# A change to a kernel

A Trainium2 kernel in Tile for eight cores. Each change is traced through the code before it is run; then its result is given, and at the end why.

## The inputs

From the reference program:

~~~python
D_MODEL = 1024
BATCH = 1
SEQ = 1024
DEPTH = 1
MIX_WIDTH = D_MODEL
POOL_WIDTH = MIX_WIDTH // 2
POOL_WINDOWS = (2, 4, 8, 16)
N_POOL_GROUPS = len(POOL_WINDOWS)
POOL_GROUP = POOL_WIDTH // N_POOL_GROUPS
NA_WIDTH = MIX_WIDTH - POOL_WIDTH
NA_HEAD_DIM = 64
NA_HEADS = NA_WIDTH // NA_HEAD_DIM
GRID_W = 64
WIN_ROWS = 8
WIN_COLS = 16
COL_BLOCK = 16
COL_BAND = 2 * WIN_COLS
N_COL_BLOCKS = GRID_W // COL_BLOCK
D_FF = 4 * D_MODEL
IN_WIDTH = POOL_WIDTH + 3 * NA_WIDTH
EPS = 1e-6
kernel_name = "hybrid_pool_neighbourhood_attn_block"
_drawn_inputs = setup_float32
def setup_float32(seed: int = 0) -> dict:
    key = jax.random.key(0)
    ks = jax.random.split(key, 12)
    f32 = jnp.float32
    x = jax.random.normal(ks[0], (BATCH, SEQ, D_MODEL), f32)
    norm_mix_g = 1.0 + 0.02 * jax.random.normal(ks[1], (DEPTH, D_MODEL), f32)
    w_in = jax.random.normal(ks[2], (DEPTH, D_MODEL, IN_WIDTH), f32) * D_MODEL ** -0.5
    w_pool = jax.random.normal(ks[3], (DEPTH, N_POOL_GROUPS, POOL_GROUP, POOL_GROUP), f32) * POOL_GROUP ** -0.5
    pool_scale = 1.0 + 0.1 * jax.random.normal(ks[4], (DEPTH, POOL_WIDTH), f32)
    rpb = 0.5 * jax.random.normal(ks[5], (DEPTH, NA_HEADS, 2 * WIN_ROWS - 1, 2 * WIN_COLS - 1), f32)
    w_out = jax.random.normal(ks[6], (DEPTH, MIX_WIDTH, D_MODEL), f32) * MIX_WIDTH ** -0.5
    norm_mlp_g = 1.0 + 0.02 * jax.random.normal(ks[7], (DEPTH, D_MODEL), f32)
    w_up = jax.random.normal(ks[8], (DEPTH, D_MODEL, D_FF), f32) * D_MODEL ** -0.5
    w_down = jax.random.normal(ks[9], (DEPTH, D_FF, D_MODEL), f32) * D_FF ** -0.5
    final_g = 1.0 + 0.02 * jax.random.normal(ks[10], (D_MODEL,), f32)
    return {"x": x, "norm_mix_g": norm_mix_g, "w_in": w_in, "w_pool": w_pool,
            "pool_scale": pool_scale, "rpb": rpb, "w_out": w_out,
            "norm_mlp_g": norm_mlp_g, "w_up": w_up, "w_down": w_down,
            "final_g": final_g}
def setup_float32(seed=0):
    import zlib
    import numpy as np
    out = dict(_drawn_inputs(seed))
    spreads = {}
    factors = {'norm_mix_g': 4.407, 'norm_mlp_g': 3.445, 'final_g': 2.916}
    for name, (base, spread) in spreads.items():
        noise = np.random.default_rng([zlib.crc32(name.encode()), seed]).standard_normal(out[name].shape)
        drawn = base * np.exp(spread * noise) if base else spread * noise
        out[name] = __import__('jax').numpy.asarray(drawn.astype(out[name].dtype))
    for name, factor in factors.items():
        out[name] = (out[name] * factor).astype(out[name].dtype)
    return out
def setup_inputs():
    return {k: jnp.asarray(v).astype(jnp.bfloat16) for k, v in setup_float32(0).items()}
~~~

## The kernel

This version passes the check below.

~~~python
import numpy as np
import ml_dtypes
import concourse.bass as bass
from concourse import mybir
from concourse.libnrt import PhysicalAddress, get_dma_mask_from_physical, logical_to_physical_core_id
ALL = ("core_a", "core_b", "hbm")
WINDOWS = (2, 4, 8, 16)
NEG = -1e30
EPS = 1e-6
BAND = ((0, 24), (8, 32), (24, 32), (40, 24))
STAGES = ((0, 32), (32, 32), (64, 32), (96, 32))
def input_shard_spec():
    return {"x": (None, ALL, None), "rpb": (None, ALL, None, None),
            "w_up": (None, None, "hbm"), "w_down": (None, "hbm", None)}
def pool_tables():
    T = 1024
    t = np.arange(T)
    tab = np.zeros((4, 128, 5, 128), np.float32)
    for g, w in enumerate(WINDOWS):
        lo = np.clip(t - w // 2, 0, T)
        hi = np.clip(t - w // 2 + w, 0, T)
        s = np.arange(T)[:, None]
        B = ((s >= lo[None]) & (s < hi[None])) / (hi - lo)[None].astype(np.float32)
        B = B - np.eye(T, dtype=np.float32)
        tab[g, :, 0] = B[0:128, 0:128]
        tab[g, :, 1] = B[128:256, 128:256]
        tab[g, :, 2] = B[896:1024, 896:1024]
        tab[g, :, 3] = B[128:256, 256:384]
        tab[g, :, 4] = B[256:384, 128:256]
    return tab.reshape(512, 640).astype(ml_dtypes.bfloat16)
def mask_table():
    q = np.zeros((64, 8, 8, 16), np.float32)
    k = np.zeros((64, 16, 64), np.float32)
    for j in range(8):
        hb, jb = j // 4, j % 4
        for r in range(8):
            for c in range(16):
                q[np.clip(16 * jb + 15 - c - 8, 0, 48), j, r, c] = 1
                q[49 + np.clip(8 * hb + 7 - r - 4, 0, 8), j, r, c] = 1
    for v in range(49):
        k[v] = np.where((np.arange(64) >= v) & (np.arange(64) < v + 16), 0.0, NEG)[None, :]
    for w in range(9):
        k[49 + w] = np.where((np.arange(16) >= w) & (np.arange(16) < w + 8), 0.0, NEG)[:, None]
    return np.concatenate([q.reshape(64, 1024), k.reshape(64, 1024)], 1).astype(ml_dtypes.bfloat16)
def const_table():
    e = np.eye(128, dtype=np.float32)
    z = np.zeros((128, 64), np.float32)
    c = [e, z]
    for b, w in BAND:
        c += [e.reshape(128, 2, 64)[:, :, b:b + w].reshape(128, 2 * w), z[:, 0:64 - 2 * w], z]
    p = np.arange(128)
    c += [(p[:, None] % m == p[None] % m).astype(np.float32) for m in sorted({m for _, m in STAGES})]
    return np.concatenate(c, 1).astype(ml_dtypes.bfloat16)
def kernel(tc, ins, outs):
    nc = tc.nc
    f32, bf, f32r = mybir.dt.float32, mybir.dt.bfloat16, mybir.dt.float32r
    AF, OP, AX, ET = mybir.ActivationFunctionType, mybir.AluOpType, mybir.AxisListType, mybir.EngineType
    GROUPS = [list(range(8))]
    PE, ACT, DVE, POOL, SP = nc.tensor, nc.scalar, nc.vector, nc.gpsimd, nc.sync
    def after(a, b):
        tc.add_manual_dep(
            a.ins, b.ins.name,
            mybir.DependencyInfo(mybir.DependencyClass.Sync, mybir.DependencyReason.DATA),
            reason="order")
    ctab = nc.inline_tensor(const_table(), name="ctab")
    ptab = nc.inline_tensor(pool_tables(), name="ptab")
    mtab = nc.inline_tensor(mask_table(), name="mtab")
    rpd = nc.dram_tensor("rpd", [24, 64], bf)
    pid = SP.partition_id()
    with tc.sbuf_pool(name="sb", bufs=1) as sb, tc.sbuf_pool(name="wk", bufs=2) as wk, \
            tc.psum_pool(name="ps", bufs=1, reuse_waits="tile") as pp, \
            tc.manual_schedule(engines={ET.PE, ET.Activation, ET.DVE, ET.Pool, ET.SP}):
        def tile(name, shape, dt=bf, tag=None):
            return sb.tile(shape, dt, name=name, tag=tag or name)
        def bank(tag, dt=f32):
            n = {"S": 3, "pt": 2, "ot": 2, "pl": 1}[tag]
            return pp.tile([128, 512 if dt == f32 else 1024], dt, name=f"{tag}b", tag=tag, bufs=n)
        hAt = tile("hAt", [128, 4, 8, 2, 128])
        Zp = tile("Zp", [64, 8, 128])
        Z = tile("Z", [128, 9, 128])
        hP = tile("hP", [128, 8, 128])
        pr = [tile(f"pr{n}", [128, 8 * m], f32) for n, (_, m) in enumerate(STAGES)]
        fa = [tile(f"fa{w}", [128, 4, 1024]) for w in range(2)]
        cm = tc.collective(replica_groups=GROUPS, sems=10 + 2 * len(STAGES),
                           shared_outs=[hAt[:], Zp[:], Z[0:64, 1:9], Z[64:128, 0:8], hP[:], *(t[:] for t in pr), fa[0][:], fa[1][:]])
        cc = cm.__enter__()
        x_sb = tile("x_sb", [128, 1024])
        gB = tile("gB", [128, 1024])
        ACT.dma_start(out=x_sb[:], in_=ins["x"][0])
        cst = tile("cst", [128, 704 + 128 * len({m for _, m in STAGES})])
        ACT.dma_start(out=cst[:, 0:128], in_=ctab[:, 0:128])
        ident = cst[:, 0:128]
        ACT.dma_start(out=gB[:], in_=ins["norm_mix_g"][:].partition_broadcast(128).rearrange("p a d -> p (a d)"))
        pad = tile("pad", [24, 64])
        mhalf = tile("mhalf", [128, 1], f32)
        qT = tile("qT", [128, 8, 128], f32r, "q4")
        kT = tile("kT", [128, 16, 64], f32r, "k4")
        vb = tile("vb", [128, 4, 4, 66])
        zero = tile("zero", [128, 384])
        DVE.memset(zero[:], 0.0)
        DVE.memset(pad[:], 0.0)
        DVE.memset(mhalf[:], -0.5)
        eps = tile("eps", [128, 1], f32)
        DVE.memset(eps[:], EPS)
        DVE.memset(vb[:, :, :, 64:66], 1.0)
        POOL.dma_start(out=pad[4:19, 16:47], in_=ins["rpb"][0, 0])
        gv = tile("gv", [12, 128])
        POOL.dma_start(out=gv[0:8, :], in_=ins["norm_mlp_g"][0].rearrange("(a p) -> a p", p=128))
        POOL.dma_start(out=gv[8:12, :], in_=ins["pool_scale"][0].rearrange("(a p) -> a p", p=128))
        win = ins["w_in"][0].rearrange("(a p) f -> p a f", p=128)
        wqk = tile("wqk", [128, 8, 128])
        wvu = tile("wvu", [128, 8, 128])
        SP.dma_start(out=wqk[:, :, 0:64], in_=win[:, :, bass.ds(pid * 64 + 512, 64)])
        SP.dma_start(out=wqk[:, :, 64:128], in_=win[:, :, bass.ds(pid * 64 + 1024, 64)])
        msk = tile("msk", [128, 2, 1024])
        SP.dma_start(out=wvu[:, :, 0:64], in_=win[:, :, bass.ds(pid * 64, 64)])
        SP.dma_start(out=wvu[:, :, 64:128], in_=win[:, :, bass.ds(pid * 64 + 1536, 64)])
        ss = tile("ss", [128, 3], f32)
        rstd = tile("rstd", [128, 1], f32)
        h = tile("h", [128, 1024])
        xg = tile("xg", [128, 512], f32)
        ACT.activation(h[:, 0:512], x_sb[:, 0:512], AF.Square, scale=1.0 / 32, accum_out=ss[:, 0:1])
        DVE.scalar_tensor_tensor(h[:, 512:1024], x_sb[:, 512:1024], 1.0 / 1024, x_sb[:, 512:1024], OP.mult, OP.mult,
                                 accum_out=ss[:, 1:2])
        DVE.scalar_tensor_tensor(ss[:, 2:3], ss[:, 0:1], EPS, ss[:, 1:2], OP.add, OP.add)
        POOL.tensor_tensor(rstd[:], ss[:, 2:3], mhalf[:], OP.pow)
        DVE.tensor_tensor(xg[:], x_sb[:, 512:1024], gB[:, 512:1024], OP.mult)
        for a in range(2):
            sl = slice(256 * a, 256 * a + 256)
            DVE.scalar_tensor_tensor(h[:, sl], x_sb[:, sl], rstd[:], gB[:, sl], OP.mult, OP.mult)
            ACT.activation(h[:, 512 + 256 * a:768 + 256 * a], xg[:, sl], AF.Copy, scale=rstd[:])
        def dummies(n, tag="pt"):
            warm = bank(tag)
            for _ in range(n):
                PE.matmul(warm[:, 0:384], zero[:, 0:128], zero[:], start=True, stop=True)
        g = tile("g", [128, 12], f32)
        hT = tile("hT", [128, 4, 2, 128])
        dummies(14, "pl")
        PIECES = (0, 2, 1, 3)
        for n, i in enumerate(PIECES):
            hps = bank(("S", "S", "S", "pt")[n], bf)[:, 0:256].rearrange("p (a t) -> p a t", a=2)
            for a in range(2):
                PE.transpose(hps[:, a, :], h[:, (2 * i + a) * 128:(2 * i + a + 1) * 128], ident)
            (DVE.tensor_copy if n % 2 else ACT.copy)(hT[:, i], hps)
        dummies(16, "pl")
        gp = bank("pt", bf)
        PE.transpose(gp[:, 0:12], gv[:], ident[0:12, 0:12])
        DVE.tensor_copy(g[:], gp[:, 0:12])
        CHUNKS = ((0, 0, 1), (0, 1, 2), (2, 0, 2), (1, 0, 2), (3, 0, 2))
        for n, (i, a0, a1) in enumerate(CHUNKS):
            inc = cc.remote_dma_broadcast_einops(hAt[:, i, :, a0:a1], hT[:, i, a0:a1], remote_sem=cc.sems[n],
                                                 repeat="R p a t -> S p R a t")
            if n == 1:
                trig = cc.last_trigger
        for n, (i, a0, a1) in enumerate(CHUNKS):
            cc.wait_inc(cc.sems[n], inc, acquire=[hAt[:, i, :, a0:a1]])
        SP.dma_start(out=rpd[:, :], in_=pad[:])
        after(SP.dma_start(out=msk[64:128], in_=mtab[:, :].rearrange("p (s a) -> p s a", s=2)), trig)
        POOL.tensor_copy(qT[64:128].rearrange("p a t -> p (a t)"), msk[64:128, 0])
        DVE.tensor_copy(kT[64:128].rearrange("p a t -> p (a t)"), msk[64:128, 1])
        U = tile("U", [128, 16, 48])
        for r in range(8):
            SP.dma_start(out=U[16 * r:16 * r + 16], in_=bass.AP(tensor=rpd, offset=64 * r, ap=[[1, 16], [64, 16], [1, 48]]))
        wout = tile("wout", [128, 8, 1024])
        wup = [tile(f"wup{i}", [128, 8, 512]) for i in range(4)]
        wdn = [tile(f"wdn{i}", [128, 4, 1024]) for i in range(4)]
        sizes = sorted({m for _, m in STAGES})
        gfin = {m: tile(f"gfin{m}", [128, 8 * m]) for m in sizes}
        wo = ins["w_out"][0].rearrange("(a p) f -> p a f", p=128)
        wu = ins["w_up"][0].rearrange("(a p) f -> p a f", p=128)
        wd = ins["w_down"][0].rearrange("(a p) f -> p a f", p=128)
        chunks = [(wout[:, 2 * i:2 * i + 2], wo[:, 2 * i:2 * i + 2]) for i in range(4)]
        for i in range(8):
            hh = i % 2
            chunks.append((wup[i // 2][:, :, 256 * hh:256 * hh + 256], wu[:, :, 256 * i:256 * i + 256]))
        for i in range(8):
            chunks.append((wdn[i // 2][:, 2 * (i % 2):2 * (i % 2) + 2], wd[:, 2 * i:2 * i + 2]))
        for m in sizes:
            for q in range(128 // m):
                chunks.append((gfin[m][m * q:m * q + m], ins["final_g"][8 * m * q:8 * m * q + 8 * m].partition_broadcast(m)))
        chunks = iter(chunks)
        def bulk(n, ev=None):
            for _ in range(n):
                o, s = next(chunks)
                d = SP.dma_start(out=o, in_=s)
                if ev is not None:
                    after(d, ev)
        SP.dma_start(out=cst[:, 128:], in_=ctab[:, 128:])
        bulk(1)
        B = tile("B", [128, 5, 128])
        SP.dma_start(out=B[:], in_=ptab[bass.ds((pid // 2) * 128, 128), :].rearrange("p (s t) -> p s t", s=5))
        bulk(1)
        wpool = tile("wpool", [64, 8, 128])
        SP.dma_start(out=wpool[:], in_=ins["w_pool"][0].rearrange("g (h c) d -> c (g h) d", h=2))
        bulk(2)
        qk = [bank("pt"), bank("pl")]
        vu = [bank("ot"), bank("ot")]
        def do_qk(n):
            i = PIECES[n]
            for b, a in ((0, 0), (0, 1), (1, 0), (1, 1)) if n == 3 else ((0, 0), (1, 0), (0, 1), (1, 1)):
                m = PE.matmul(qk[b][:], wqk[:, 2 * i + a, :], hAt[:, i, 4 * b:4 * b + 4, a, :],
                              start=(n == 0 and a == 0), stop=(n == 3 and a == 1))
        def do_vu(n):
            i = PIECES[n]
            for a in range(2):
                for j in range(8):
                    PE.matmul(vu[j // 4][:, 128 * (j % 4):128 * (j % 4) + 128], hAt[:, i, j, a, :], wvu[:, 2 * i + a, :],
                              start=(n == 0 and a == 0 and j % 4 == 0), stop=(n == 3 and a == 1), skip_group_check=True)
        do_qk(0)
        do_vu(0)
        do_qk(1)
        do_vu(1)
        do_qk(2)
        do_qk(3)
        do_vu(2)
        dummies(1, "S")
        uv = tile("uv", [128, 8, 128])
        for hb in range(2):
            ACT.copy(kT[0:64, 8 * hb:8 * hb + 8], qk[hb][64:128].rearrange("p (r c) -> p r c", r=8))
        for hb in range(2):
            DVE.tensor_scalar(qT[0:64, 4 * hb:4 * hb + 4].rearrange("p j (r c) -> p j r c", r=8),
                              qk[hb][0:64].rearrange("p (r j c) -> p j r c", r=8, j=4)[:, :, ::-1, ::-1], 0.125, None, OP.mult)
        OT = tile("OT", [64, 8, 128])
        pT = tile("pT", [64, 8, 128])
        S, P, pt, PT, O, Ob, nm = ({} for _ in range(7))
        obs = [tile(f"ob{i}", [128, 128]) for i in range(2)]
        for o in obs:
            POOL.memset(o[:, 64:128], 0.0)
        def fA(j):
            hb, jb = j // 4, j % 4
            b, w = BAND[jb]
            S[j] = bank("S")[:, 0:12 * w]
            PE.matmul(S[j], qT[:, j, :], kT[:, 4 * hb:4 * hb + 12, b:b + w], start=True, stop=False)
            c0 = (16, 8, 8, 8)[jb]
            PE.matmul(S[j], ident, U[:, 4 - 4 * hb:16 - 4 * hb, c0:c0 + w], start=False, stop=True)
        def fM(j):
            nm[j] = wk.tile([128, 1], f32, name="nm", bufs=3)
            DVE.tensor_reduce(nm[j][:], S[j], AX.X, OP.max, negate=True)
        def fE(j):
            P[j] = wk.tile([128, 384], bf, name="P", bufs=3)[:, 0:12 * BAND[j % 4][1]]
            ACT.activation(P[j], S[j], AF.Exp, bias=nm[j][:])
        def fB(j):
            w = 4 * BAND[j % 4][1]
            pt[j] = bank("pt", bf)[0:w, 0:384].rearrange("p (c q) -> p c q", c=3)
            for c in range(3):
                PE.transpose(pt[j][:, c, :], P[j][:, w * c:w * c + w], ident)
        def fBc(j):
            PT[j] = wk.tile([128, 3, 128], bf, name="PT", bufs=2)[0:4 * BAND[j % 4][1]]
            ACT.copy(PT[j], pt[j])
        def fC(j):
            hb, jb = j // 4, j % 4
            O[j] = bank("ot")[:, 0:65]
            for c in range(3):
                PE.matmul(O[j], PT[j][:, c, :], vb[0:4 * BAND[jb][1], jb, hb + c, 0:65], start=(c == 0), stop=(c == 2))
        def fN(j):
            rec = wk.tile([128, 1], f32, name="rec")
            DVE.reciprocal(rec[:], O[j][:, 64:65])
            Ob[j] = obs[j % 2]
            DVE.tensor_scalar(Ob[j][:, 0:64], O[j][:, 0:64], rec[:], None, OP.mult)
        def fD(j):
            hb, jb = j // 4, j % 4
            ot = bank("pl", bf)[:, 0:128]
            PE.transpose(ot, Ob[j][:], ident)
            o = OT[:, 4 * hb:4 * hb + 4].rearrange("p s (r c) -> p (s r) c", r=2)[:, :, 16 * jb:16 * jb + 16]
            DVE.tensor_copy(o, ot[0:64, ::-1].rearrange("p (r c) -> p r c", r=8))
        def pooled():
            pl = bank("pl")
            for jj in range(4):
                for half in range(2):
                    j = 4 * half + jj
                    o = pl[64 * half:64 * half + 64, 128 * jj:128 * jj + 128]
                    pos = dict(skip_group_check=True, tile_position=(0, 64 * half))
                    mid = 0 if j == 0 else (2 if j == 7 else 1)
                    PE.matmul(o, uv[:, j, 0:64], B[:, mid, :], start=(jj == 0), stop=False, **pos)
                    if j > 0:
                        PE.matmul(o[:, 0:16], uv[:, j - 1, 0:64], B[:, 3, 0:16], start=False, stop=(j == 7), **pos)
                    if j < 7:
                        PE.matmul(o[:, 112:128], uv[:, j + 1, 0:64], B[:, 4, 112:128], start=False, stop=True, **pos)
            return pl
        fA(0)
        fA(1)
        do_vu(3)
        fA(2)
        fM(0)
        fE(0)
        fM(1)
        fE(1)
        ACT.copy(uv[:, 0:4, :], vu[0][:].rearrange("p (j c) -> p j c", j=4))
        DVE.tensor_copy(uv[:, 4:8, :], vu[1][:].rearrange("p (j c) -> p j c", j=4))
        fM(2)
        fB(0)
        fBc(0)
        fE(2)
        fA(3)
        for b in range(4):
            if b % 2 == 0:
                vps = bank("ot")
            for par in range(2):
                c0 = 192 + 128 * b - 2 * BAND[b][1] * par
                PE.matmul(vps[:, 256 * (b % 2):256 * (b % 2) + 256], cst[:, c0:c0 + 128],
                          uv[:, par::2, 64:128], start=(b % 2 == 0 and par == 0), stop=(par == 1), skip_group_check=True)
            if b % 2 == 1:
                o = vb[:, b - 1:b + 1, :, 0:64].rearrange("p b g c -> p (b g) c")
                (DVE.tensor_copy if b == 1 else ACT.copy)(o, vps[:].rearrange("p (a c) -> p a c", c=64))
        fM(3)
        pl = pooled()
        mixT = tile("mixT", [128, 4, 128])
        xp = []
        def mix():
            mx = bank("S")
            for gi in range(4):
                for hh in range(2):
                    PE.matmul(mx[:, 128 * gi:128 * gi + 128], wpool[:, 2 * gi + hh, :], Zp[:, 2 * gi + hh, :],
                              start=(gi == 0 and hh == 0), stop=(hh == 1), skip_group_check=True)
            return mx
        def mixc(gi):
            ACT.activation(mixT[:, gi, :], mx[:, 128 * gi:128 * gi + 128], AF.Copy, scale=g[:, 8 + gi:9 + gi])
        def xin(n, tag):
            xp.append(bank(tag)[:, 0:256])
            PE.matmul(xp[n], ident, x_sb[:, 256 * n:256 * n + 256], start=True, stop=False)
        def xpool(n, gis):
            for gi in gis:
                PE.matmul(xp[n], mixT[:, gi, :], wout[:, gi, 256 * n:256 * n + 256], start=False, stop=False)
        for s in range(1, 10):
            if s < 8:
                fB(s)
            if s + 3 < 8:
                fA(s + 3)
            if s == 7:
                mixc(0)
                mixc(1)
            if s < 8:
                fBc(s)
            if s + 3 < 8:
                fM(s + 3)
            if s + 2 < 8:
                fE(s + 2)
            if s < 9:
                fC(s - 1)
                fN(s - 1)
            if s == 8:
                xpool(0, (0, 1))
                xpool(1, (0, 1))
            if s >= 2:
                fD(s - 2)
            if s == 1:
                flat = pT[:].rearrange("p (h a) t -> p h (a t)", h=2)
                ACT.copy(flat[:, 0], pl[0:64])
                pc = DVE.tensor_copy(flat[:, 1], pl[64:128])
                inc = cc.remote_dma_broadcast_einops(Zp[:], pT[:], remote_sem=cc.sems[5], rearrange="R p S t -> S p R t")
                bulk(3, pc)
                cc.wait_inc(cc.sems[5], inc, acquire=[Zp[:]])
            if s == 6:
                mx = mix()
                xin(0, "S")
                xin(1, "S")
            if s == 7:
                mixc(2)
                mixc(3)
        xin(2, "S")
        xin(3, "ot")
        root = tile("root", [128, 1], f32)
        ACT.activation(root[:], eps[:], AF.Sqrt)
        inc = cc.remote_dma_broadcast_einops(Z[0:64, 1:9], OT[:], remote_sem=cc.sems[6], rearrange="R p S t -> S p R t")
        inc += cc.remote_dma_broadcast_einops(Z[64:128, 0:8], OT[:], remote_sem=cc.sems[6], rearrange="R p S t -> S p R t")
        trig = cc.last_trigger
        cc.wait_inc(cc.sems[6], inc, acquire=[Z[0:64, 1:9], Z[64:128, 0:8]])
        bulk(5, trig)
        x2 = tile("x2", [128, 1024], f32, "q4")
        x2b = tile("x2b", [128, 1024], bf, "h")
        h2T = tile("h2T", [128, 8, 128])
        xpool(0, (2, 3))
        xpool(1, (2, 3))
        xpool(3, range(4))
        xpool(2, range(4))
        def fT(n):
            for a in range(2):
                k = 2 * n + a
                tp = bank("pt", bf)[:, 0:128]
                PE.transpose(tp, x2b[:, 128 * k:128 * k + 128], ident)
                if a == 0:
                    DVE.tensor_scalar(h2T[:, k, :], tp, g[:, k:k + 1], None, OP.mult)
                else:
                    ACT.activation(h2T[:, k, :], tp, AF.Copy, scale=g[:, k:k + 1])
        for n in range(4):
            for i in range(4):
                PE.matmul(xp[n], Z[:, 2 * i + 1, :], wout[:, 4 + i, 256 * n:256 * n + 256], start=False, stop=(i == 3))
            (ACT.copy if n % 2 else DVE.tensor_copy)(x2b[:, 256 * n:256 * n + 256], xp[n])
            if n > 0:
                fT(n - 1)
        up0 = bank("ot")
        def do_up(up, i, kh, src):
            for f in range(4):
                for k in range(4 * kh, 4 * kh + 4):
                    m = PE.matmul(up[:, 128 * f:128 * f + 128], wup[i][:, k, 128 * f:128 * f + 128], src[:, k, :],
                                  start=(k == 0 and f == 0), stop=(k == 7), skip_group_check=True)
            return m
        do_up(up0, 0, 0, h2T)
        fT(3)
        def to_peer(pairs, sem):
            for arm in tc.SwitchCoreId([ET.Pool], n=128):
                me = int(arm) % 128
                pa = PhysicalAddress.from_phys(me ^ 1, node_id=arm.node_id_4)
                for dst, src in pairs:
                    cc.remote_dma(dst, src, remote_sem=sem, pid=pa.pnc, routing_id=pa.rid,
                                  dma_engine_mask=get_dma_mask_from_physical(me, me ^ 1))
            cc.wait_inc(sem, 16 * len(pairs), acquire=[dst for dst, _ in pairs])
        to_peer([(hP[:], h2T[:])], cc.sems[7])
        ss2 = tile("ss2", [128, 4], f32)
        r2 = tile("r2", [128, 1], f32)
        junk = tile("junk", [128, 1024])
        for n in range(4):
            sl = slice(256 * n, 256 * n + 256)
            DVE.tensor_copy(x2[:, sl], xp[n])
        for n in range(2):
            sl = slice(512 * n, 512 * n + 512)
            ACT.activation(junk[:, sl], x2[:, sl], AF.Square, scale=1.0 / 32, accum_out=ss2[:, n:n + 1])
        DVE.scalar_tensor_tensor(r2[:], ss2[:, 0:1], EPS, ss2[:, 1:2], OP.add, OP.add)
        DVE.reciprocal(r2[:], r2[:])
        x2r = tile("x2r", [128, 1024], f32, "k4")
        x2s = []
        for t0, m in STAGES:
            x2s.append(x2r[:, 8 * t0:8 * t0 + 8 * m])
            for q in range(128 // m):
                POOL.tensor_copy(x2s[-1][m * q:m * q + m], x2[t0:t0 + m, 8 * m * q:8 * m * q + 8 * m])
        hid = [tile(f"hid{w}", [128, 16, 128]) for w in range(2)]
        for w in range(2):
            src = (h2T, hP)[w]
            for i in range(4):
                up = up0 if w == i == 0 else bank(("ot", "pt")[i % 2])
                if w or i:
                    do_up(up, i, 0, src)
                m = do_up(up, i, 1, src)
                if w == 0 and i == 0:
                    bulk(8 + sum(128 // q for q in sizes), m)
                hs = hid[w][:, 4 * i:4 * i + 4, :].rearrange("p a t -> p (a t)")
                rl = wk.tile([128, 512], bf, name="rl")
                ACT.activation(rl[:], up[:], AF.Relu)
                DVE.scalar_tensor_tensor(hs, up[:], 0.0, rl[:], OP.max, OP.mult)
        yq = [bank("ot"), bank("ot")]
        part = tile("part", [128, 1024], f32)
        for n in range(2):
            for f in range(16):
                PE.matmul(yq[n][:], hid[1][:, f, :], wdn[f // 4][:, f % 4, 512 * n:512 * n + 512], start=(f == 0), stop=(f == 15))
            lo = 512 * n
            DVE.tensor_copy(part[:, lo:lo + 256], yq[n][:, 0:256])
            ACT.copy(part[:, lo + 256:lo + 512], yq[n][:, 256:512])
            to_peer([(pr[i][m * q:m * q + m], part[t0:t0 + m, 8 * m * q:8 * m * q + 8 * m])
                     for i, (t0, m) in enumerate(STAGES) for q in range(n * 64 // m, (n + 1) * 64 // m)], cc.sems[8 + n])
        junk = tile("junk2", [128, 512])
        msum = {m: tile(f"msum{m}", [128, 128], f32) for m in sizes}
        r2s = tile("r2s", [128, len(STAGES)], f32)
        for i, m in enumerate(sizes):
            ACT.copy(msum[m][:], cst[:, 704 + 128 * i:832 + 128 * i])
        for n, (t0, m) in enumerate(STAGES):
            for q in range(128 // m):
                ACT.copy(r2s[m * q:m * q + m, n:n + 1], r2[t0:t0 + m])
        out = outs[0][0].rearrange("(r p) f -> p r f", p=128)
        xs, x3, xg3, ss3, s3, r3, fin = ([None] * len(STAGES) for _ in range(7))
        def residual(n):
            xs[n] = tile(f"xs{n}", [128, 8 * STAGES[n][1]], f32)
            DVE.scalar_tensor_tensor(xs[n][:], pr[n][:], r2s[:, n:n + 1], x2s[n], OP.mult, OP.add)
        def down(n, c0, c1, hook=None):
            t0, m = STAGES[n]
            y = bank("S")[:, 0:c1 - c0]
            for f in range(16):
                for q in range(128 // m):
                    PE.matmul(y[m * q:m * q + m], hid[0][:, f, t0:t0 + m], wdn[f // 4][:, f % 4, 8 * m * q + c0:8 * m * q + c1],
                              start=(f == 0), stop=(f == 15), skip_group_check=True, tile_position=(0, m * q))
                if hook and f == hook[0]:
                    hook[1]()
            return y
        def sum3(n, y, c0, c1):
            sl = slice(c0, c1)
            DVE.scalar_tensor_tensor(x3[n][:, sl], y, r2s[:, n:n + 1], xs[n][:, sl], OP.mult, OP.add)
        def squares(n, i, c0, c1, dve=False):
            sl = slice(c0, c1)
            if dve:
                DVE.scalar_tensor_tensor(junk[:, sl], x3[n][:, sl], 1.0 / 1024, x3[n][:, sl], OP.mult, OP.mult,
                                         accum_out=ss3[n][:, i:i + 1])
            else:
                ACT.activation(junk[:, sl], x3[n][:, sl], AF.Square, scale=1.0 / 32, accum_out=ss3[n][:, i:i + 1])
        def scale(n):
            m = STAGES[n][1]
            DVE.tensor_tensor(xg3[n][:], x3[n][:], gfin[m][:], OP.mult)
        def total(n, i=0, stop=True):
            if i == 0:
                s3[n] = bank("pl")
            PE.matmul(s3[n][:, 0:1], msum[STAGES[n][1]][:], ss3[n][:, i:i + 1], start=(i == 0), stop=stop)
        def root3(n):
            ACT.activation(ss3[n][:, 3:4], s3[n][:, 0:1], AF.Sqrt, bias=eps[:])
        def recip3(n):
            DVE.reciprocal(r3[n][:], ss3[n][:, 3:4])
        def finish(n):
            m = STAGES[n][1]
            DVE.tensor_scalar(fin[n][:, 0:5 * m], xg3[n][:, 0:5 * m], r3[n][:], None, OP.mult)
            ACT.activation(fin[n][:, 5 * m:], xg3[n][:, 5 * m:], AF.Copy, scale=r3[n][:])
        def gather(n):
            t0, m = STAGES[n]
            sems = cc.sems[10 + 2 * n:12 + 2 * n]
            for arm in tc.SwitchCoreId([ET.Pool], n=512):
                rank = arm.logical % 8
                phys = [logical_to_physical_core_id(arm.logical - rank + r, arm.node_id_4) for r in range(8)]
                mask = [get_dma_mask_from_physical(p, phys[0]) for p in phys]
                w = rank // 4
                pa = PhysicalAddress.from_phys(phys[0], node_id=arm.node_id_4)
                for q in range(128 // m):
                    cc.remote_dma(fa[w][t0:t0 + m, rank % 4, 8 * m * q:8 * m * q + 8 * m], fin[n][m * q:m * q + m], remote_sem=sems[w],
                                  pid=pa.pnc, routing_id=pa.rid, dma_engine_mask=mask[rank])
                if rank == 0:
                    for w in range(2):
                        cc.wait_inc(sems[w], sum(bin(k).count("1") for k in mask[4 * w:4 * w + 4]) * (128 // m), acquire=[fa[w][t0:t0 + m]])
        def stores(n, parts, kinds):
            t0, m = STAGES[n]
            for arm in tc.SwitchCoreId(kinds, n=512):
                if arm.logical % 8 == 0:
                    for e, a, b in parts:
                        e.dma_start(out=out[t0:t0 + m, a:b, :], in_=fa[a // 4][t0:t0 + m, a % 4:(b - 1) % 4 + 1, :])
        last = len(STAGES) - 1
        def send(n):
            finish(n)
            gather(n)
            if n < last:
                stores(n, [(SP, 0, 4), (SP, 4, 8)], [ET.SP])
        residual(0)
        for n, (t0, m) in enumerate(STAGES):
            x3[n] = tile(f"x3{n}", [128, 8 * m], f32)
            xg3[n] = tile(f"xg3{n}", [128, 8 * m], f32)
            ss3[n] = tile(f"ss3{n}", [128, 4], f32)
            r3[n] = tile(f"r3{n}", [128, 1], f32)
            fin[n] = tile(f"fin{n}", [128, 8 * m])
            hook = (15 if n < last else 13, lambda: total(n - 1)) if n else None
            if n < last:
                y = down(n, 0, 8 * m, hook)
                if n:
                    root3(n - 1)
                sum3(n, y, 0, 8 * m)
                if n:
                    recip3(n - 1)
                    send(n - 1)
                squares(n, 0, 0, 8 * m)
                scale(n)
                residual(n + 1)
            else:
                y = down(n, 0, 6 * m, hook)
                root3(n - 1)
                recip3(n - 1)
                sum3(n, y, 0, 6 * m)
                send(n - 1)
                squares(n, 0, 0, 6 * m)
                y = down(n, 6 * m, 8 * m)
                total(n, 0, False)
                sum3(n, y, 6 * m, 8 * m)
                squares(n, 1, 6 * m, 8 * m, True)
                total(n, 1)
                scale(n)
                root3(n)
                recip3(n)
                send(n)
        cm.__exit__(None, None, None)
        stores(last, [(SP, 0, 4), (ACT, 4, 8)], [ET.SP, ET.Activation])
~~~

## The check

Each version is built for the chip and then run in the instruction-level simulator with its race detector on. The run must end, and the outputs must be finite and agree with the reference within bounds. A version can fail by a data race, a semaphore race, a deadlock, NaN or inf, wrong values, a read of memory that it has not written, or a refusal by the build. The simulator fills memory that was never written with NaN and refuses most reads of bytes that still belong to an earlier tile. Tile gives a tile its slot at its first write; tiles of one tag take their slots in the order in which the code first writes them, while other ready work may be reordered; a deadlock over slots is found when the kernel is built. The race detector takes semaphore waits and drains, with what follows from them, as order. Queue order serves between TensorE's matmuls and transposes, except in the row-tile case below; on another engine it does not order a compute instruction's write after an earlier compute instruction's read, whatever the distance. It also counts as data races, when nothing orders them, two engines on one PSUM bank and 32-partition quadrant, reads included; two matmuls from different row tiles of one tiling mode into one bank and quadrant; and two Pool instructions in which different Q7 cores both read or both write the same 16 partitions, the cores being counted from each operand's start partition. A wait on an engine's compute instruction covers its earlier compute instructions. Most reads of SBUF or PSUM bytes last written under another tensor's name are refused, padding included.

## Change 1, to the kernel above

~~~diff
--- before.py
+++ after.py
@@ -232,7 +232,9 @@
             S[j] = bank("S")[:, 0:12 * w]
             PE.matmul(S[j], qT[:, j, :], kT[:, 4 * hb:4 * hb + 12, b:b + w], start=True, stop=False)
             c0 = (16, 8, 8, 8)[jb]
-            PE.matmul(S[j], ident, U[:, 4 - 4 * hb:16 - 4 * hb, c0:c0 + w], start=False, stop=True)
+            m = PE.matmul(S[j], ident, U[:, 4 - 4 * hb:16 - 4 * hb, c0:c0 + w], start=False, stop=True)
+            if j == 3:
+                bulk(1, m)
         def fM(j):
             nm[j] = wk.tile([128, 1], f32, name="nm", bufs=3)
             DVE.tensor_reduce(nm[j][:], S[j], AX.X, OP.max, negate=True)
@@ -264,7 +266,7 @@
             o = OT[:, 4 * hb:4 * hb + 4].rearrange("p s (r c) -> p (s r) c", r=2)[:, :, 16 * jb:16 * jb + 16]
             DVE.tensor_copy(o, ot[0:64, ::-1].rearrange("p (r c) -> p r c", r=8))
         def pooled():
-            pl = bank("pl")
+            pl = bank("S")
             for jj in range(4):
                 for half in range(2):
                     j = 4 * half + jj
@@ -303,11 +305,10 @@
                 o = vb[:, b - 1:b + 1, :, 0:64].rearrange("p b g c -> p (b g) c")
                 (DVE.tensor_copy if b == 1 else ACT.copy)(o, vps[:].rearrange("p (a c) -> p a c", c=64))
         fM(3)
-        pl = pooled()
         mixT = tile("mixT", [128, 4, 128])
         xp = []
         def mix():
-            mx = bank("S")
+            mx = bank("pt")
             for gi in range(4):
                 for hh in range(2):
                     PE.matmul(mx[:, 128 * gi:128 * gi + 128], wpool[:, 2 * gi + hh, :], Zp[:, 2 * gi + hh, :],
@@ -326,9 +327,6 @@
                 fB(s)
             if s + 3 < 8:
                 fA(s + 3)
-            if s == 7:
-                mixc(0)
-                mixc(1)
             if s < 8:
                 fBc(s)
             if s + 3 < 8:
@@ -338,25 +336,24 @@
             if s < 9:
                 fC(s - 1)
                 fN(s - 1)
-            if s == 8:
-                xpool(0, (0, 1))
-                xpool(1, (0, 1))
             if s >= 2:
                 fD(s - 2)
-            if s == 1:
+            if s == 5:
+                pl = pooled()
                 flat = pT[:].rearrange("p (h a) t -> p h (a t)", h=2)
                 ACT.copy(flat[:, 0], pl[0:64])
                 pc = DVE.tensor_copy(flat[:, 1], pl[64:128])
                 inc = cc.remote_dma_broadcast_einops(Zp[:], pT[:], remote_sem=cc.sems[5], rearrange="R p S t -> S p R t")
-                bulk(3, pc)
+                bulk(1, pc)
                 cc.wait_inc(cc.sems[5], inc, acquire=[Zp[:]])
             if s == 6:
-                mx = mix()
                 xin(0, "S")
                 xin(1, "S")
-            if s == 7:
-                mixc(2)
-                mixc(3)
+        mx = mix()
+        DVE.tensor_tensor(mixT[:, 0:2], mx[:, 0:256].rearrange("p (a t) -> p a t", a=2),
+                          g[:, 8:10].unsqueeze(2).to_broadcast([128, 2, 128]), OP.mult)
+        mixc(2)
+        mixc(3)
         xin(2, "S")
         xin(3, "ot")
         root = tile("root", [128, 1], f32)
@@ -369,10 +366,9 @@
         x2 = tile("x2", [128, 1024], f32, "q4")
         x2b = tile("x2b", [128, 1024], bf, "h")
         h2T = tile("h2T", [128, 8, 128])
-        xpool(0, (2, 3))
-        xpool(1, (2, 3))
-        xpool(3, range(4))
-        xpool(2, range(4))
+        for gi in range(4):
+            for n in range(4):
+                xpool(n, (gi,))
         def fT(n):
             for a in range(2):
                 k = 2 * n + a
~~~

### Trace

1. Hunks in order.
 - `fA`: the second matmul's result is kept in `m`; at `j == 3` one `bulk(1, m)` is issued (SP queue, `chunks` iterator).
 - `pooled`: its bank moves from tag `pl` (1 slot) to tag `S` (3 slots).
 - The call `pl = pooled()` before the loop goes; `mix` takes its bank from `pt` instead of `S`.
 - `mixc(0)`/`mixc(1)` at s = 7 and `xpool` at s = 8 go.
 - The pool block moves from s = 1 to s = 5, with `pooled()` inside it and `bulk(3, pc)` reduced to `bulk(1, pc)`; `cc.sems[5]`, `Zp` and `pT` move with it.
 - `mix` moves behind the loop; a DVE `tensor_tensor` writes `mixT[:, 0:2]`, and ACT writes the other two.
 - `xpool` becomes a gi-outer loop over four banks.

2. Names. `m` in `fA` is a local of that function, so it disturbs no outer `m`. `bulk` and `chunks` are defined above `fA`'s first call. `mx` is read by `mixc` only after `mx = mix()`. The names resolve.

3. Tag `S`, by hand. The order of first writes is S0 to S3 before the loop, S4 to S7 at s = 1 to 4, then `pl` at s = 5, `xp[0]` and `xp[1]` at s = 6, and `xp[2]` after the loop. Three slots: `pl` takes S5's slot, whose last reader is `fE(5)` at s = 3. `xp[0]` takes S6's (`fE(6)` at s = 4). `xp[1]` takes S7's (`fE(7)` at s = 5, standing before `pooled()`). `xp[2]` takes `pl`'s, freed by `ACT.copy(flat[:, 0], pl[0:64])` and the DVE copy of the other half, both earlier in code. No slot waits on a later instruction, so there is no cycle here.

4. Tags `pt`, `pl`, `ot`. `mx` follows pt[7], so it takes the slot of pt[6], released by `fBc(6)`. The eight `fT` banks follow; the second needs `mx` released, which happens after `mixc(3)`, ahead of any `fT`. Tag `pl` now goes from `qk[1]` directly to `fD(0)`; `qk[1]` was read out by the kT and qT copies before the loop. `ot` keeps its sequence. These close as well.

5. Could DVE and ACT collide on `mx`? DVE reads columns 0:256 and ACT columns 256:512 of one bank, on the same quadrants. The Trainium skill's PSUM page says two different engines on one bank and quadrant at once raise a collision even at disjoint columns. `mx` is one tile, and Tile's bank tracker serialises any same-bank pair of two engines within a tensor; the printed `part` copies out of `yq[n]` have the same form. The copies of `pl` use partitions 0:64 and 64:128, thus different quadrants. Not a race.

6. Operands of the new `tensor_tensor`: `mx[:, 0:256]` as [128, 2, 128] in PSUM fp32, `g[:, 8:10]` broadcast to [128, 2, 128] in SBUF fp32, and bf16 output in SBUF. One PSUM tensor input is allowed on VectorE, and all operands start at partition 0. `g` was written from `gp` long before. Columns 8 and 9 are the `pool_scale` groups 0 and 1 that `mixc(0)` and `mixc(1)` applied, so the values match.

7. `Zp`. The broadcast, `cc.wait_inc(cc.sems[5], inc, acquire=[Zp[:]])` and the count `inc` move together. `mix()` reads `Zp` after s = 5, therefore behind the acquire. Every core sends before it waits, and `pT` depends on `uv` and `B` only, so no core waits on a peer's later step. `sems[5]` is still used once. No semaphore fault follows.

8. Accumulation in `xp`. `xin(n)` starts each bank, and all `mixT` and `Z` matmuls use `start=False`; the four tiles lie in four banks, so gi-outer order merely interleaves separate groups. `xpool` for gi 0 to 3 runs once per n. The sums are complete.

9. Does the reduced `bulk` still empty the list? Length of `chunks`: wout 4; wup 8; wdn 8; gfin, with `sizes` = [32], 128 // 32 = 4. Total 24.
 Calls before the change: 1 + 1 + 2 + 3 + 5 + (8 + 4) = 24, exactly the list.
 Calls after it: 1 + 1 + 2, then 1 in `fA(3)`, 1 at s = 5, then 5, then 12. That makes 23.
 `fA` is called once with j = 3, so its `bulk(1, m)` runs once. No later hunk touches `bulk(8 + sum(128 // q for q in sizes), m)`, still 12. One chunk stays in the iterator.

10. Which chunk is lost? Indices 0–3 are wout; 4 (at `fA(3)`) and 5 (at s = 5) are the two halves of wup0; 6–10 follow the `Z` broadcast; 11–22 come with the last call. Chunk 11, the second half of wup3, is issued in the w = 0, i = 0 body, ahead of the i = 3 matmuls that read it. Chunks 12–19 are wdn; 20, 21 and 22 are gfin q = 0, 1, 2. Index 23 is q = 3: `gfin[32][96:128]`, from `final_g[768:1024]`. It is never issued.

11. Does anything else write those bytes? `gfin32` is a `sb` tile with its own tag and `bufs=1`; the only writers are the `chunks` entries. The reader is `scale`: `DVE.tensor_tensor(xg3[n][:], x3[n][:], gfin[m][:], OP.mult)`, over all 128 partitions, at n = 0 already. Partitions 96–127 of `gfin32` are then read without ever having been written. The simulator holds NaN there, so `xg3`, `fin` and, by the gather, output columns 768–1023 would carry NaN on every schedule.

12. Weighing. Slots, banks, the semaphore and the new operand hold. The single fault is the missing 24th bulk load, certain on every schedule and first met at `scale(0)`. Its root is a read of never-written SBUF, with NaN in the output as its consequence. The forecast is a failure as an uninitialised read, with a report as NaN the close alternative.

Verdict before the run: it reads memory that it has not written, or goes out of bounds (chance of passing: 3 in 100).

### Result

The version read memory that it had not written, or went out of bounds.

~~~text
concourse.bass_interp.WorkerFailure: Worker process crashed during simulation: 1 (exit code 1), 2 (exit code 1), 5 (exit code 1)
Worker 1 raised RuntimeError: Attempt to read data for sbuf tensor gfin32_247 (id: 46) accessed memory that's partially uninitialized
(The other workers' errors are in this exception's `raised`, and on stderr.)
~~~

## Trying a fix

Steps 9 to 11 found this fault. The message's `gfin32_247` is `gfin[32]`, whose `[96:128]` is chunk 23, unissued because the calls total 23 of 24. The shortfall dates from `bulk(1, pc)`; taking two there restores the later chunk positions.

~~~diff
--- before.py
+++ after.py
@@ -345,5 +345,5 @@
                 pc = DVE.tensor_copy(flat[:, 1], pl[64:128])
                 inc = cc.remote_dma_broadcast_einops(Zp[:], pT[:], remote_sem=cc.sems[5], rearrange="R p S t -> S p R t")
-                bulk(1, pc)
+                bulk(2, pc)
                 cc.wait_inc(cc.sems[5], inc, acquire=[Zp[:]])
             if s == 6:
~~~

The calls now take 1 + 1 + 2 + 1 + 2 + 5 + 12 = 24 chunks, so `gfin[32]` is written on all partitions before `scale(0)` and the iterator ends exactly. Chunk 6, the first half of `wup1`, now waits for `pc` and is written once into its own tile. No tile or semaphore is added. What remains is a fault behind the crash in the moved pool block or in the `xpool` order, which steps 3 to 8 make unlikely. Chance of passing: 93 in 100.

The patched version passed the check.

The run confirms that the 24 loads suffice under the check; the patched version was not run on a chip. The patch cures the fault, since the missing load is issued. It gives up part of the cut from `bulk(3, pc)`: two loads now wait for `pc`. Adding the draw at `bulk(5, trig)` instead would also reach 24. The pass covers the hunks together and proves none of them alone.

## Why change 1 failed

Bytes must be written before they are read; the rule comes from the stated check. Before the change, the draws from `chunks` added up to its exact length, and nothing else kept the last load from being left out, because an iterator that is not emptied raises no error.

A chip would be harmed (not run): output columns 768 to 1023 would be scaled by whatever SBUF held instead of `final_g`.

The trace in hindsight. Steps 9 to 11 decided it, and their totals and index ranges hold on a recount. Step 11's account of NaN reaching `fin` was not run, since the simulator refused the read first. The closures on slots, on `mx`, on the new operand and on `sems[5]` agree with the patched version, which differs from the failing one in one bulk count; that pass covers the simulator, not a chip. No second fault showed.

To carry over. When a change moves or resizes calls that draw from one shared iterator of loads, add up all the draws against the list's length and find which last entry is lost and who reads it.
